# A change to a kernel

A Trainium2 kernel in Tile. Each change is traced through the code before it is run; then its result is given, and at the end why.

## The inputs

From the reference program:

~~~python
D_MODEL = 1024
BATCH = 1
SEQ = 2048
DEPTH = 2
GRID_W = 64
CTX_LEN = 256
N_EVEN = (DEPTH + 1) // 2
N_ODD = DEPTH // 2
NORM_EPS = 1e-6
SSD_WIDTH = D_MODEL
SSD_HEAD_DIM = 64
SSD_HEADS = SSD_WIDTH // SSD_HEAD_DIM
SSD_GROUPS = 4
SSD_STATE = 128
SSD_CONV = 5
SSD_CHUNK = 128
CONV_CH = SSD_WIDTH + 2 * SSD_GROUPS * SSD_STATE
S5_WIDTH = D_MODEL // 2
S5_GROUP = 16
S5_GROUPS = S5_WIDTH // S5_GROUP
S5_STATE = 64
DT_MIN = 1e-3
DT_MAX = 1e-1
EVEN_CUTS = [SSD_WIDTH, SSD_WIDTH + CONV_CH, SSD_WIDTH + CONV_CH + 2 * SSD_HEADS,
             SSD_WIDTH + CONV_CH + 2 * SSD_HEADS + S5_WIDTH]
EVEN_IN = EVEN_CUTS[-1] + S5_WIDTH
EVEN_OUT = SSD_WIDTH + S5_WIDTH
ATTN_HEAD_DIM = 64
ATTN_Q_HEADS = D_MODEL // ATTN_HEAD_DIM
ATTN_KV_HEADS = 4
ATTN_Q_BLOCK = 128
Q_W = ATTN_Q_HEADS * ATTN_HEAD_DIM
KV_W = ATTN_KV_HEADS * ATTN_HEAD_DIM
ODD_CUTS = [Q_W, Q_W + KV_W, Q_W + 2 * KV_W]
ODD_IN = 2 * Q_W + 2 * KV_W
ROPE_PAIRS = ATTN_HEAD_DIM // 4
ROPE_THETA = 10000.0
~~~

The reference program's inputs, by name, type and shape:

~~~text
x: float32 [1, 2048, 1024]
c: float32 [1, 1024]
ctx: float32 [1, 256, 1024]
c_ctx: float32 [1024]
ada_w: float32 [2, 1024, 3072]
ada_b: float32 [2, 3072]
ev_w_in: float32 [1, 1024, 4128]
ev_conv_w: float32 [1, 2048, 5]
ev_conv_b: float32 [1, 2048]
ev_dt_bias: float32 [1, 2, 16]
ev_a_log: float32 [1, 2, 16]
ev_d_ssd: float32 [1, 16]
ev_ssd_norm: float32 [1, 1024]
ev_lam_re: float32 [1, 2, 32, 64]
ev_lam_im: float32 [1, 2, 32, 64]
ev_log_step: float32 [1, 2, 32]
ev_b_re: float32 [1, 32, 64, 16]
ev_b_im: float32 [1, 32, 64, 16]
ev_c_re: float32 [1, 2, 32, 16, 64]
ev_c_im: float32 [1, 2, 32, 16, 64]
ev_d_s5: float32 [1, 512]
ev_glu_w: float32 [1, 512, 512]
ev_glu_b: float32 [1, 512]
ev_w_out: float32 [1, 1536, 1024]
od_w_in: float32 [1, 1024, 2560]
od_q_gain: float32 [1, 64]
od_k_gain: float32 [1, 64]
od_w_out: float32 [1, 1024, 1024]
final_gain: float32 [1024]
~~~

## The kernel

This version passes the check below. Parts that the changes do not touch are left out, as marked.

~~~python
import math
from contextlib import ExitStack
import concourse.bass as bass
import concourse.tile as tile
from concourse import mybir
from concourse._compat import with_exitstack
from concourse.masks import make_identity
F32 = mybir.dt.float32
F32R = mybir.dt.float32r
F16 = mybir.dt.float16
BF16 = mybir.dt.bfloat16
AF = mybir.ActivationFunctionType
# ... lines 13 to 16 left out
P = 128
DM = 1024
KC = DM // P
T = 2304
# ... lines 21 to 25 left out
        self.ctx, self.tc, self.nc, self.I, self.S = ctx, tc, tc.nc, I, S
def sub_lo(eng, lo, full, hi):
    eng.tensor_tensor(out=lo, in0=full, in1=hi.bitcast(F32), op=ALU.subtract)
def mm3(nc, ps, ah, al, bh, bl, n, first=True, last=True):
    for k in range(n):
        nc.tensor.matmul(ps, ah(k), bh(k), start=first and k == 0, stop=False)
        nc.tensor.matmul(ps, ah(k), bl(k), start=False, stop=False)
        nc.tensor.matmul(ps, al(k), bh(k), start=False, stop=last and k == n - 1)
def rms_rstd(E, pool, x, width, tag, junk):
    nc = E.nc
    ss = pool.tile([P, 1], F32, tag=tag + "s", name=tag + "s")
    nc.scalar.activation(out=junk, in_=x, func=AF.Square, accum_out=ss)
    r = pool.tile([P, 1], F32, tag=tag + "r", name=tag + "r")
    nc.gpsimd.tensor_scalar(out=r, in0=ss, scalar1=1.0 / width, scalar2=EPS, op0=ALU.mult, op1=ALU.add)
    nc.gpsimd.tensor_tensor(out=r, in0=r, in1=E.mhalf, op=ALU.pow)
    return r
# ... lines 42 to 46 left out
def modulation(E, parts, width, pool, wps, bufs=2, psbufs=1, ahead=None, bank=None):
    nc, I, S = E.nc, E.I, E.S
    jobs = [dict(layer=l, c=c, col=col) for l, c0, c1, col in parts for c in range(c0, c1, width)]
    n = width // P
    def fetch(j):
        J = jobs[j]
        J["w"] = pool.tile([P, KC, width], F32, tag="adaw", name="adaw", bufs=bufs)
        b, o = divmod(J["c"], 512)
        for ks in (slice(0, KC // 2), slice(KC // 2, KC)):
# ... lines 56 to 63 left out
    def rows(J):
        J["m"] = pool.tile([2, width], F32, tag="modr", name="modr")
        nc.scalar.activation(out=J["m"], in_=J["ps"][0:2, :width], func=AF.Copy)
        c = J["c"] - 2 * DM
        if c >= 0:
            nc.sync.dma_start(out=S["gate"][J["layer"], :, c:c + width], in_=J["m"])
    def turn(J):
        if J["c"] < 2 * DM:
            J["pt"] = wps.tile([P, 4, 2], F32, tag="modt", name="modt", bufs=1)
            for k in range(n):
                nc.tensor.transpose(J["pt"][:, k, :], J["m"][:, k * P:(k + 1) * P], E.ident[0:2, 0:2])
    def store(J):
        if J["c"] < 2 * DM:
            a, k0 = divmod(J["c"] // P, KC)
            nc.vector.tensor_scalar(out=J["col"][:, a, k0:k0 + n], in0=J["pt"][:, :n], scalar1=float(a), scalar2=None,
# ... lines 79 to 89 left out
def late_modulation(E, pool, wps, bank):
    return modulation(E, [(0, 2 * DM, 3 * DM, None), (1, 0, 3 * DM, E.col1)], 256, pool, wps, bank=bank)
def even_projections(E, last):
    nc, I, S, tc = E.nc, E.I, E.S, E.tc
    v, gp = nc.vector, nc.gpsimd
    NT = T // P
    with ExitStack() as ctx:
# ... lines 97 to 103 left out
        tps = ctx.enter_context(tc.tile_pool(name="ev_tp", bufs=3, space=PSUM, reuse_waits="tile"))
# ... lines 105 to 112 left out
        def split(blk):
            wh = wpool.tile([P, KC, P], F32R, tag="wh", name="wh", bufs=4)
            wl = wpool.tile([P, KC, P], F32R, tag="wl", name="wl", bufs=4)
            for h, r in enumerate(raw.pop(blk)):
                ks = slice(h * KC // 2, (h + 1) * KC // 2)
                nc.scalar.activation(out=wh[:, ks], in_=r, func=AF.Copy)
# ... lines 119 to 131 left out
        def to_natural(pool, src, dst, t0, n, c0):
# ... lines 133 to 136 left out
            o = pool.tile([P, 512], F32, tag="nat", name="nat")
# ... lines 138 to 141 left out
        with tc.tile_pool(name="ev_st", bufs=2, reuse_waits="tile") as st:
            X = {}
            def load(ti, queue=nc.sync):
                x = st.tile([P, DM], F32, tag="x", name="x", bufs=3)
# ... lines 146 to 148 left out
            def norm(ti):
                x = X[ti]
                r = rms_rstd(E, st, x, DM, "nx", st.tile([P, 512], F32, tag="nat", name="junk").bitcast(BF16))
                v.tensor_scalar(out=x, in0=x, scalar1=r, scalar2=None, op0=ALU.mult)
            def transposed(ti, q):
                i, t = where[ti]
                s = 1 if i == 0 else 0
                tk = slice(t * P, (t + 1) * P)
                x = X[ti]
                ks = slice(4 * q, 4 * q + 4)
                pt = tps.tile([P, 512], F32, tag="tp", name="tp")
                for k in range(4):
                    nc.tensor.transpose(pt[:, k * P:(k + 1) * P], x[:, (4 * q + k) * P:(4 * q + k + 1) * P], E.ident)
                a = st.tile([P, 4, P], F32, tag="a", name="a")
                for k in range(4):
                    kk = 4 * q + k
                    nc.scalar.activation(out=a[:, k], in_=pt[:, k * P:(k + 1) * P], func=AF.Identity,
# ... lines 166 to 178 left out
            def prepare(n):
                nonlocal ready
                for _ in range(n):
                    if ready < 2 * NT:
                        ti, q = divmod(ready, 2)
# ... lines 184 to 190 left out
            for i, (t0, n) in enumerate(TB):
                for blk in range(4):
# ... lines 193 to 200 left out
                    o = st.tile([P, 512], F32, tag="act", name="act")
                    nc.scalar.activation(out=o[:, :n], in_=ps[:, :n], func=AF.Copy)
                    nc.sync.dma_start(out=S["uT"][blk * P:(blk + 1) * P, t0:t0 + n], in_=o[:, :n])
                    later.append(lambda o=o, t0=t0, n=n, blk=blk: to_natural(st, o, S["un"], t0, n, blk * P))
# ... lines 205 to 211 left out
        def halo(r, n, prev):
            if prev is None:
# ... lines 214 to 234 left out
        def time_step_weights():
# ... lines 236 to 238 left out
            nc.scalar.activation(out=w[0], in_=dr, func=AF.Copy)
# ... lines 240 to 242 left out
        for cb in range(16):
            w = W.pop(cb + 4)
            prev = None
            for i, (t0, n) in enumerate(TB):
# ... lines 247 to 255 left out
                nc.scalar.activation(out=r[:, 2:2 + n], in_=ps[:, :n], func=AF.Copy)
# ... lines 257 to 263 left out
        for i in (2, 1, 0, 4, 3):
# ... lines 265 to 267 left out
            o = cpool.tile([P, 512], F32, tag="act", name="act", bufs=4) if i != 3 else last
# ... lines 269 to 271 left out
    return lambda: nc.sync.dma_start(out=S["dtT"][:, TB[3][0]:TB[3][0] + TB[3][1]], in_=last[0:32])
NCH = T // P
BORDER = [1, 0] + list(range(NCH - 1, 1, -1))
def ssd_prepare(E, sp, bank):
    nc, I, S = E.nc, E.I, E.S
# ... lines 277 to 336 left out
    v.tensor_tensor(out=fl(q), in0=fl(x), in1=fl(lnd), op=ALU.subtract)
# ... lines 338 to 340 left out
    for d in range(2):
# ... lines 342 to 345 left out
        pt = bank()[:, :W1]
        nc.tensor.matmul(pt, ones[:, 2], f1(la), start=True, stop=True)
        yield
        v.tensor_tensor(out=f1(q), in0=pt, in1=f1(x), op=ALU.subtract)
        nc.scalar.activation(out=f1(e), in_=pt, func=AF.Exp)
# ... lines 351 to 353 left out
    v.tensor_tensor(out=fl(lnd), in0=fl(lnd), in1=fl(x), op=ALU.subtract)
# ... lines 355 to 374 left out
    def tile(self, i, shape, dt, name):
        return self.pool.tile(shape, dt, tag=f"g{i}", name=name)
# ... lines 377 to 385 left out
def gate_weights(nc, slots, engines, dst, src, c0):
# ... lines 387 to 394 left out
    for k in range(0, n, 2):
        hi, lo = [w[k // 2] for w in dst]
        fetch(k + 2)
        raw = raws.pop(0)
        nc.scalar.activation(out=hi, in_=raw, func=AF.Copy)
        sub_lo(engines[k // 2 % len(engines)], lo, raw, hi)
# ... lines 401 to 403 left out
def ssd(E, keep, slots):
    nc, I, S, tc = E.nc, E.I, E.S, E.tc
    v, gp = nc.vector, nc.gpsimd
    NBK = 256
    hv = lambda t: t.rearrange("p (h q) -> p h q", q=64)
    with ExitStack() as outer:
# ... lines 410 to 423 left out
        def split_chunk(a, c):
            nc.scalar.activation(out=AH[:, c % 2], in_=a, func=AF.Copy)
# ... lines 426 to 437 left out
        def load_decays(h, pool):
            c, j = divmod(h, 2)
# ... lines 440 to 447 left out
        def mask(h, d):
            c, j = divmod(h, 2)
# ... lines 450 to 453 left out
        def decays(h, d, i0=0, i1=8):
            c, j = divmod(h, 2)
# ... lines 456 to 458 left out
        def both(h):
            c, j = divmod(h, 2)
# ... lines 461 to 467 left out
        def decay(d, c, sin):
            s = xq.tile([P, 1024], F32, tag="s", name="s")
            if sin is not None:
# ... lines 471 to 473 left out
        def state(psum, b, xw, s, first, j):
            ps = psum.tile([P, 512], F32, tag="st", name="st")
# ... lines 476 to 479 left out
            sl = slice(j * 512, (j + 1) * 512)
            if first:
# ... lines 482 to 484 left out
        with ExitStack() as ctx:
            wp = ctx.enter_context(tc.tile_pool(name="sg_w", bufs=1, reuse_waits="tile"))
            sp = ctx.enter_context(tc.tile_pool(name="sg_s", bufs=1, reuse_waits="tile"))
# ... lines 488 to 490 left out
            tps = ctx.enter_context(tc.tile_pool(name="sg_t", bufs=2, space=PSUM, reuse_waits="tile"))
            sps = ctx.enter_context(tc.tile_pool(name="sg_p", bufs=2, space=PSUM, reuse_waits="tile"))
# ... lines 493 to 499 left out
            def load_s5(n):
                tb = slice(n * NBK, (n + 1) * NBK)
# ... lines 502 to 512 left out
            NB_ = T // NBK
            ORDER = list(reversed(range(NB_)))
# ... lines 515 to 525 left out
            def gate_unit(n, o, gT):
                ps = mps.tile([P, 512], F32, tag="mm", name="mm")
                os_ = slice(o * P, (o + 1) * P)
# ... lines 529 to 533 left out
            def activate(n):
# ... lines 535 to 539 left out
                for q in range(2):
                    pt = tps.tile([P, 512], F32, tag="tp", name="tp")
                    for k in range(2):
                        for t in range(2):
                            nc.tensor.transpose(pt[:, (2 * k + t) * P:(2 * k + t + 1) * P],
                                                YT[n][t][:, (2 * q + k) * P:(2 * q + k + 1) * P], E.ident)
                    for k in range(2):
                        kk = 2 * q + k
                        v.scalar_tensor_tensor(out=uT[:, kk], in0=uT[:, kk], scalar=cols[:, kk:kk + 1],
                                               in1=pt[:, k * NBK:(k + 1) * NBK], op0=ALU.mult, op1=ALU.add)
                    ks = slice(2 * q, 2 * q + 2)
# ... lines 551 to 561 left out
                for x, t, r, ks in ge:
                    v.scalar_tensor_tensor(out=x, in0=t, scalar=1.0, in1=x, op0=ALU.add, op1=ALU.mult)
                    nc.scalar.activation(out=yh[:, ks], in_=uT[:, ks], func=AF.Copy)
                    sub_lo(v, yl[:, ks], uT[:, ks], yh[:, ks])
                    yield
            def glu_unit(n, o, gT, out_):
                yh, yl = GLU[n]
                ps = mps.tile([P, 512], F32, tag="mm", name="glu")
                os_ = slice(o * P, (o + 1) * P)
# ... lines 571 to 590 left out
            def sweep_step():
# ... lines 592 to 596 left out
                for j in range(2):
                    state(sps, b, xw, s, sb[0] is None, j)
# ... lines 599 to 631 left out
            for i, n in enumerate(ORDER):
                ahead = lambda j: ORDER[i + j] if i + j < NB_ else None
                gT = sp.tile([P, 4, NBK], F32, tag="gT", name="gT")
                act = activate(n)
                pre = ahead_steps() if i == NB_ - 1 else iter(())
                if i:
                    next(act)
                    if ahead(1) is not None:
                        load_s5(ahead(1))
                for o in range(4):
# ... lines 642 to 655 left out
                    if 2 < i < NB_ - 1 and o == 0:
# ... lines 657 to 660 left out
                if ahead(1) is not None:
                    split_block(ahead(1))
                if ahead(2) is not None:
# ... lines 664 to 677 left out
        with ExitStack() as ctx:
# ... lines 679 to 682 left out
            psum = ctx.enter_context(tc.tile_pool(name="so_p", bufs=2, space=PSUM, reuse_waits="tile"))
# ... lines 684 to 697 left out
            def norm(c):
                C[c]["r"] = rms_rstd(E, yz, C[c]["y"], DM, "yr", C[c]["z"])
# ... lines 700 to 708 left out
            def weights(h):
                c, j = divmod(h, 2)
# ... lines 711 to 734 left out
            def across(c, j, sf):
                D = C[c]
                for d, st in ((0, sf), (1, D["sb"])):
                    if st is None:
                        continue
                    po = psum.tile([P, 512], F32, tag="yo", name="yo")
                    for gg in range(2):
                        g = 2 * j + gg
                        nc.tensor.matmul(po[:, gg * 256:(gg + 1) * 256], D["cT"][:, g], st[:, g * 256:(g + 1) * 256],
# ... lines 744 to 768 left out
            for h in range(NH + 1):
                c, j = divmod(h, 2)
# ... lines 771 to 782 left out
                for u in {NH - 3: (h, h + 1), NH - 2: (h + 1,)}.get(h, (h,)):
                    if 2 < u < NH and h < NH - 1:
                        z_unit(*divmod(u, 2))
# ... lines 786 to 791 left out
                for t in TY.pop(h - 1, ()):
                    cc, jj = divmod(h - 1, 2)
# ... lines 794 to 808 left out
                if live:
                    pd = inner(c, j)
                    if c + 1 < NCH:
                        state(stp, C[c]["b"], C[c]["xw"], SF[c + 1], SF[c] is None, j)
# ... lines 813 to 828 left out
NK = T // 16
# ... lines 830 to 854 left out
def cmul(eng, outr, outi, ar, ai, br, bi, t0, t1):
# ... lines 856 to 860 left out
    tt(out=outr, in0=outr, in1=t0, op=ALU.subtract)
# ... lines 862 to 871 left out
def s5_parameters(E):
    nc, I, S, tc = E.nc, E.I, E.S, E.tc
    v = nc.vector
    with tc.tile_pool(name="s5p", bufs=1, reuse_waits="tile") as sp:
# ... lines 876 to 878 left out
        lr, li, st, ph, r, q = mk("lr"), mk("li"), mk("st"), mk("ph"), mk("r"), mk("q")
        nc.sync.dma_start(out=lr, in_=I["lam_re"])
        nc.sync.dma_start(out=li, in_=I["lam_im"])
        nc.sync.dma_start(out=st, in_=I["log_step"])
# ... lines 883 to 890 left out
        exp_accurate(nc, sp, st, st, [P, NG])
        v.tensor_tensor(out=ph, in0=li, in1=st, op=ALU.mult)
        v.tensor_tensor(out=st, in0=lr, in1=st, op=ALU.mult)
        exp_accurate(nc, sp, st, st, [P, NG])
# ... lines 895 to 902 left out
        sn, cs = mk("sn"), mk("cs")
        nc.scalar.activation(out=sn, in_=r, func=AF.Sin)
        nc.scalar.activation(out=cs, in_=r, func=AF.Sin, scale=0.5)
        v.tensor_tensor(out=cs, in0=cs, in1=cs, op=ALU.mult)
        v.tensor_scalar(out=cs, in0=cs, scalar1=-2.0, scalar2=1.0, op0=ALU.mult, op1=ALU.add)
        ar, ai = PWr[:, 1], PWi[:, 1]
        v.tensor_tensor(out=ar, in0=st, in1=cs, op=ALU.mult)
        v.tensor_tensor(out=ai, in0=st, in1=sn, op=ALU.mult)
# ... lines 911 to 922 left out
        v.tensor_tensor(out=f_i, in0=t0, in1=t1, op=ALU.subtract)
# ... lines 924 to 934 left out
        F, B = slice(0, 64), slice(64, P)
        for w, pb, pc in ((PWr, R["PBr"], R["PCr"]), (PWi, R["PBi"], R["PCi"])):
            v.tensor_copy(pb[F], w[F, 0:16][:, ::-1])
            v.tensor_copy(pb[B], w[B, 0:16])
            v.tensor_copy(pc[F], w[F, 0:17][:, ::-1])
# ... lines 940 to 947 left out
def s5(E, finish, slots):
    nc, I, S, tc = E.nc, E.I, E.S, E.tc
    NB = NG // 8
    F, B = slice(0, 64), slice(64, P)
    v, gp = nc.vector, nc.gpsimd
    with ExitStack() as ctx:
        pp = ctx.enter_context(tc.tile_pool(name="s5par", bufs=1, reuse_waits="tile"))
        RT = pp.tile([P, sum(w for _, w in S5R[2:])], F32, tag="RT", name="RT")
        R = s5_views(RT, S5R[2:])
        uT = pp.tile([P, NG, 2, NK], F32, tag="s5uT", name="s5uT")
        V = pp.tile([P, NK + 1, 2, NG], F32, tag="s5V", name="s5V")
        ctx.enter_context(tc.manual_schedule())
        def ctable(pr, pi, xr, xi, n, conj, o_r, o_i, tile_, engines):
# ... lines 961 to 969 left out
            er.tensor_tensor(out=o_r, in0=o_r, in1=t, op=ALU.add if conj else ALU.subtract)
# ... lines 971 to 973 left out
            ei.tensor_tensor(out=o_i, in0=o_i, in1=t2, op=ALU.subtract if conj else ALU.add)
        with tc.tile_pool(name="s5a", bufs=2, reuse_waits="tile") as sa, tc.tile_pool(name="s5b", bufs=3, space=PSUM, reuse_waits="tile") as bps:
            first = sum(w for _, w in S5R[:4])
            R0 = sa.tile([P, first], F32, tag="R0", name="R0", bufs=1)
            nc.sync.dma_start(out=R0, in_=S["s5r"][:, :first])
            R0 = s5_views(R0, S5R[:4])
            U, US, BM, UV = {}, {}, {}, {}
            def load_u(bt):
                if bt < NB:
                    c0 = P * bt
                    U[bt] = [sa.tile([n, 16, P], F32, tag="u" + c, name="u" + c) for c, n in (("l", P), ("c", KCTX))]
                    for t, rows in zip(U[bt], (slice(NCTX, None), slice(0, NCTX))):
                        nc.sync.dma_start(out=t, in_=S["un"][rows, c0:c0 + P].rearrange("(k s) c -> k s c", s=16))
            def by_group(bt):
                if bt < NB:
                    US[bt] = []
                    for c, t in zip("lc", U.pop(bt)):
                        w = sa.tile([t.shape[0], 8, 16, 16], F32, tag="us" + c, name="us" + c)
                        nc.scalar.activation(out=w, in_=t.rearrange("k s (g j) -> k g s j", j=16), func=AF.Copy)
                        US[bt].append(w.rearrange("k g s j -> k g (s j)"))
                        yield
            def tables_b(j, engines):
                if j < NG // 4:
                    sl = slice(4 * j, 4 * j + 4)
# ... lines 998 to 1000 left out
            def front_u(g):
                if g < NG:
                    us, gl = US[g // 8], g % 8
                    pu = bps.tile([P, 2, NK], F32, tag="pu", name="pu")
                    for sb in range(2):
                        bs = slice(sb * P, (sb + 1) * P)
                        nc.tensor.transpose(pu[:, sb, 0:KCTX], us[1][:, gl, bs], E.ident[:KCTX, :KCTX])
                        nc.tensor.transpose(pu[:, sb, KCTX:], us[0][:, gl, bs], E.ident)
                    v.tensor_copy(uT[:, g], pu)
            def front_b(g):
                if g < NG:
                    pb = bps.tile([P, 2, 2, P], F32, tag="pb", name="pb")
                    for ri, t in enumerate(BM[g // 4]):
                        for sb in range(2):
                            nc.tensor.transpose(pb[:, ri, sb], t[:, g % 4, sb * 8:sb * 8 + 8].rearrange("p s j -> p (s j)"), E.ident)
                    UV[g] = slots.tile(6 + g % 3, [P, 2, 2, P], F32, "bT")
                    nc.scalar.activation(out=UV[g], in_=pb, func=AF.Copy)
            def chunk_inputs(g):
                bT = UV.pop(g)
                pv = bps.tile([P, 2, NK], F32, tag="pv", name="pv", bufs=2)
                for ri in range(2):
                    for sb in range(2):
                        nc.tensor.matmul(pv[:, ri], bT[:, ri, sb], uT[:, g, sb], start=(sb == 0), stop=(sb == 1))
                vo = lambda a, lo, hi: V[a, lo:hi, :, g].rearrange("p k r -> p r k")
                nc.scalar.activation(out=vo(F, 1, NK + 1), in_=pv[F], func=AF.Copy)
                v.tensor_copy(vo(B, 1, KCTX + 1)[:, :, ::-1], pv[B, :, 0:KCTX])
                v.tensor_copy(vo(B, KCTX + 1, NK + 1)[:, :, ::-1], pv[B, :, KCTX:])
# ... lines 1028 to 1062 left out
        def load_tt(g, tt=None):
            if tt is None:
# ... lines 1065 to 1073 left out
        def own_chunk(g):
            py = ps.tile([P, 2, NK], F32, tag="pu", name="py")
# ... lines 1076 to 1078 left out
            nc.scalar.activation(out=uT[:, g], in_=py, func=AF.Copy)
        AHEAD = dict(zip(range(OWN0, NK - 1, 7), [*range(0, 20, 2), 17, *range(20, 28, 2)]))
        EARLY = set(AHEAD.values())
        with tc.tile_pool(name="s5s", bufs=2, reuse_waits="tile") as ss:
# ... lines 1083 to 1085 left out
            def inputs(q):
                for n, t in zip(("bbr", "bbi"), L48):
                    for a, o in ((F, 0), (B, 16), (slice(0, P), 32)):
                        nc.scalar.activation(out=t[a, :, o:o + 16], in_=R[n][a, 4 * q:4 * q + 4], func=AF.Copy)
            def tables(q):
                sl = slice(4 * q, 4 * q + 4)
# ... lines 1092 to 1094 left out
            def tables_mm(q):
                for g in (0, 2):
                    Q = ss.tile([48, 2, 272], F32, tag="Q", name="Q", bufs=2)
                    for gl in range(2):
                        pq = ps.tile([48, 272], F32, tag="pv", name="pq")
                        for ri in range(2):
                            nc.tensor.matmul(pq, L48[ri][:, g + gl], fl(CT[q][ri][:, g + gl], 0, 17), start=(ri == 0), stop=(ri == 1))
                        nc.scalar.activation(out=Q[:, gl], in_=pq, func=AF.Copy)
# ... lines 1103 to 1109 left out
            mods = late_modulation(E, ss, mps, lambda: ps.tile([P, 512], F32, tag="pb", name="modps"))
# ... lines 1111 to 1133 left out
        steps = ssd_prepare(E, ctx.enter_context(tc.tile_pool(name="ssd_p", bufs=1, reuse_waits="tile")),
                            lambda: ps.tile([P, 288], F32, tag="pv", name="prep"))
        def states(q):
            H = sy.tile([P, 2, 4, NK], F32, tag="H", name="H")
            hin = lambda a, lo, hi, ri: V[a, lo:hi, ri, 4 * q:4 * q + 4].rearrange("p k g -> p g k")
            HQ[q] = H
            for ri in range(2):
                nc.scalar.activation(out=H[F, ri], in_=hin(F, 0, NK, ri), func=AF.Copy)
# ... lines 1142 to 1144 left out
        def outputs(g):
            q, gl = divmod(g, 4)
            H = HQ[q]
            py = ps.tile([P, 2, NK], F32, tag="pu", name="py")
# ... lines 1149 to 1157 left out
            else:
                nc.scalar.activation(out=yT, in_=py, func=AF.Copy)
            return yT
        def back(g, yT):
            q, gl = divmod(g, 4)
# ... lines 1163 to 1165 left out
            po = ps.tile([P, 2, 2, P], F32, tag="pb", name="po")
# ... lines 1167 to 1169 left out
            cs = slice(gl * 16, gl * 16 + 16)
            v.tensor_copy(yl[:, :, cs][:, ::-1], po[:, 0].rearrange("p a (t i) -> p (a t) i", i=16))
            nc.scalar.activation(out=yc[:, :, cs][:, ::-1], in_=po[0:KCTX, 1].rearrange("p a (t i) -> p (a t) i", i=16), func=AF.Copy)
# ... lines 1173 to 1178 left out
        def gate_parts():
            hi, lo = E.w1
# ... lines 1181 to 1185 left out
            def split(k):
                for i, w in enumerate(E.w1):
                    w.append(slots.part(2 + 2 * k + i))
                nc.scalar.activation(out=hi[k], in_=raws[k], func=AF.Copy)
                sub_lo(gp, lo[k], raws[k], hi[k])
# ... lines 1191 to 1202 left out
        E.w1, E.a = ([], []), []
# ... lines 1204 to 1211 left out
        for g in range(NG):
# ... lines 1213 to 1228 left out
            if prev:
                back(*prev)
            prev = cur
        back(*prev)
        for _ in steps:
            pass
NQH, NKV, HD = 16, 4, 64
def split_raw(nc, eng, hi, lo, raw):
    nc.scalar.activation(out=hi, in_=raw, func=AF.Copy)
    sub_lo(eng, lo, raw, hi)
def even_output_odd_projections(E, finish, keep):
    nc, I, S, tc = E.nc, E.I, E.S, E.tc
    v, gp = nc.vector, nc.gpsimd
    NT = T // P
    with ExitStack() as ctx:
        tp = ctx.enter_context(tc.tile_pool(name="od_r", bufs=2, reuse_waits="tile"))
        sp = ctx.enter_context(tc.tile_pool(name="od_s", bufs=2, reuse_waits="tile"))
        mps = ctx.enter_context(tc.tile_pool(name="od_p", bufs=5, space=PSUM, reuse_waits="tile"))
        tps = ctx.enter_context(tc.tile_pool(name="od_t", bufs=3, space=PSUM, reuse_waits="tile"))
# ... lines 1248 to 1251 left out
        def load_e(i):
            Y[i] = sp.tile([P, DM], F32, tag="h", name="y")
# ... lines 1254 to 1259 left out
        def load_x(i):
            X[i] = xp.tile([P, DM], F32, tag="x", name="x")
            c0 = i * P - NCTX
            nc.sync.dma_start(out=X[i], in_=I["ctx"][i * P:(i + 1) * P, :] if c0 < 0 else I["x"][c0:c0 + P, :])
        def split_s5(i):
            ch, cl, o = AB[i][2:]
            nc.scalar.activation(out=ch, in_=o, func=AF.Copy)
            sub_lo(gp, cl, o, ch)
        def transpose_y(i, q):
# ... lines 1269 to 1271 left out
            pt = tps.tile([P, 512], F32, tag="tp", name="tp")
            for k in range(4):
                kk = 4 * q + k
                nc.tensor.transpose(pt[:, k * P:(k + 1) * P], Y[i][:, kk * P:(kk + 1) * P], E.ident)
            ks = slice(4 * q, 4 * q + 4)
            p4 = pt.rearrange("p (k t) -> p k t", t=P)
            nc.scalar.activation(out=AB[i][0][:, ks], in_=p4, func=AF.Copy)
# ... lines 1279 to 1298 left out
        def fetch_w(b, k, tag):
            if tag is None:
# ... lines 1301 to 1317 left out
        def split_e(j):
# ... lines 1319 to 1324 left out
            for i in range(2):
                g = cols[:, k + i:k + i + 1]
                nc.scalar.activation(out=eh[:, i], in_=raw[:, i], func=AF.Copy, scale=g)
                v.scalar_tensor_tensor(out=el[:, i], in0=raw[:, i], scalar=g, in1=eh[:, i].bitcast(F32),
                                       op0=ALU.mult, op1=ALU.subtract)
        def gains():
            for i, n in enumerate(("q_gain", "k_gain")):
# ... lines 1332 to 1334 left out
                sw = lambda a: a.rearrange("p (x y c) -> p x y c", x=2, y=2)
                gp.tensor_scalar(out=sw(gn[:, i, 1]), in0=sw(gn[:, i, 0])[:, :, ::-1], scalar1=1.0, scalar2=None, op0=ALU.mult)
# ... lines 1337 to 1342 left out
        def residual(i, c, po):
            cs = slice(c * 512, (c + 1) * 512)
            g = gate[1 if i * P < NCTX else 0]
            t = tp.tile([P, 512], F32, tag="t1", name="t", bufs=3)
            v.tensor_tensor(out=t, in0=po, in1=g[:, cs], op=ALU.mult)
            gp.tensor_tensor(out=X[i][:, cs], in0=X[i][:, cs], in1=t, op=ALU.add)
# ... lines 1349 to 1359 left out
        def rotate(ps, nh, tab, ss):
# ... lines 1361 to 1363 left out
            if tab is None:
# ... lines 1365 to 1374 left out
        def store_split(t1, nb, dh, dl, r0, c0, eng=nc.sync):
            pt = tps.tile([P, 512], F32, tag="tp", name="tp")
            for b in range(nb):
                nc.tensor.transpose(pt[:, b * P:(b + 1) * P], t1[:, b * P:(b + 1) * P], E.ident)
            w = nb * P
            hi = tp.tile([P, 512], F32R, tag="qh", name="qh", bufs=1)
            lo = tp.tile([P, 512], F32R, tag="ql", name="ql", bufs=1)
            nc.scalar.activation(out=hi[:, :w], in_=pt[:, :w], func=AF.Copy)
            sub_lo(v, lo[:, :w], pt[:, :w], hi[:, :w])
            def store():
                for d, t in ((dh, hi), (dl, lo)):
                    eng.dma_start(out=d[r0:r0 + w, c0:c0 + P].rearrange("(b p) t -> p b t", p=P),
                                  in_=t[:, :w].bitcast(F32).rearrange("p (b t) -> p b t", t=P))
            if eng is nc.sync:
# ... lines 1389 to 1392 left out
        def load(ti):
            x = sp.tile([P, DM], F32, tag="h", name="h")
            nc.sync.dma_start(out=x, in_=S["h"][ti * P:(ti + 1) * P, :])
            cs = None
            if ti * P >= NCTX:
                cs = tp.tile([P, 2, HD], F32, tag="cs", name="cs", bufs=1)
                nc.sync.dma_start(out=cs, in_=I["rope"][ti * P - NCTX:(ti + 1) * P - NCTX])
            XS[ti] = (x, cs)
        def prepare_norm(ti):
            x, cs = XS[ti]
# ... lines 1403 to 1406 left out
            r = rms_rstd(E, tp, x.rearrange("p (k c) -> p k c", c=P), DM, "hr", al)
            v.tensor_scalar(out=x, in0=x, scalar1=r, scalar2=None, op0=ALU.mult)
            AS[ti] = (ah, al)
            if cs is not None:
                tabs = tp.tile([P, 2, 2, HD], F32, tag="tabs", name="tabs")
                for i in range(2):
                    gp.tensor_tensor(out=tabs[:, i], in0=cs, in1=gn[:, i], op=ALU.mult)
                TABS[ti] = tabs
        def prepare_transpose(ti, q):
# ... lines 1416 to 1418 left out
            pt = tps.tile([P, 512], F32, tag="tp", name="tp")
            for k in range(4):
                kk = 4 * q + k
                nc.tensor.transpose(pt[:, k * P:(k + 1) * P], x[:, kk * P:(kk + 1) * P], E.ident)
            a = sp.tile([P, 4, P], F32, tag="t2", name="a")
            for k in range(4):
                kk = 4 * q + k
                v.tensor_scalar(out=a[:, k], in0=pt[:, k * P:(k + 1) * P], scalar1=E.col1[:, 1, kk, s:s + 1],
                                scalar2=E.col1[:, 0, kk, s:s + 1], op0=ALU.mult, op1=ALU.add)
            ks = slice(4 * q, 4 * q + 4)
            nc.scalar.activation(out=ah[:, ks], in_=a, func=AF.Copy)
# ... lines 1430 to 1463 left out
        for s_ in (1, 0):
            gate[s_] = ep.tile([P, DM], F32, tag=f"gate{s_}", name=f"gate{s_}")
            nc.sync.dma_start(out=gate[s_], in_=S["gate"][0, s_:s_ + 1].broadcast_to([P, DM]))
# ... lines 1467 to 1532 left out
        for ti in range(NT):
# ... lines 1534 to 1551 left out
            nc.scalar.activation(out=o, in_=ps[:, 256:512], func=AF.Copy)
# ... lines 1553 to 1573 left out
            for b in range(2):
                ps = proj(b)
                run_later(LATE)
                ss = head_norm(ps, 8)
                t1 = rotate(ps, 8, TABS[ti][:, 0], ss)
                later.append(lambda t1=t1, b=b, c0=c0, queue=queue: store_split(
                    t1, 4, S["qh"], S["ql"], b * 512, c0, queue))
                if b == 0 and ti + 1 < NT:
                    prepare_transpose(ti + 1, 0)
                if ti == FIRST:
                    for k in range(0, 4, 2):
                        split_w(4, 4 * b + k, v)
                if ti + 1 == NT:
                    next(scale, None)
            for b in range(2):
                ps = proj(3 + b)
                run_later(0 if b else LATE)
                o = tp.tile([P, 512], F32, tag="t1", name="so", bufs=3)
                nc.scalar.activation(out=o, in_=ps, func=AF.Silu)
                queue.dma_start(out=S["sg"][c0:c0 + P, b * 512:(b + 1) * 512], in_=o)
                if b == 0 and ti + 1 < NT:
                    prepare_transpose(ti + 1, 1)
# ... lines 1596 to 1604 stand in the diff
VPOOL = (0, 2)
LOGP = 12 * math.log(2.0)
NS = T // P
SBANKS = [(0, 512), (512, 512), (1024, 512), (1536, 512), (2048, 256)]
def value_scale(E, pool, spool, psum, vm):
    nc = E.nc
    v = nc.vector
    m = pool.tile([P, 2], F32, tag="vm2", name="m")
    v.tensor_reduce(out=m[:, 0:1], in_=vm[:, 0], axis=AX.X, op=ALU.max)
    v.tensor_reduce(out=m[:, 1:2], in_=vm[:, 1], axis=AX.X, op=ALU.min)
    v.scalar_tensor_tensor(out=m[:, 0:1], in0=m[:, 1:2], scalar=-1.0, in1=m[:, 0:1], op0=ALU.mult, op1=ALU.max)
    one = spool.tile([1, P], F32, tag="vo", name="one", bufs=1)
    nc.gpsimd.memset(one, 1.0)
    yield
    pt = psum.tile([P, 512], F32, tag="tp", name="vt")
    nc.tensor.transpose(pt[0:1, 0:P], m[:, 0:1], E.ident)
    mm = pool.tile([1, 4], F32, tag="vmm", name="mm")
    v.tensor_reduce(out=mm[:, 0:1], in_=pt[0:1, 0:P], axis=AX.X, op=ALU.max)
    v.tensor_scalar(out=mm[:, 0:1], in0=mm[:, 0:1], scalar1=1e-30, scalar2=1e30, op0=ALU.max, op1=ALU.min)
    i32 = mybir.dt.int32
    v.tensor_scalar(out=mm[:, 1:2].bitcast(i32), in0=mm[:, 0:1].bitcast(i32), scalar1=23, scalar2=23,
                    op0=ALU.logical_shift_right, op1=ALU.logical_shift_left)
# ... lines 1627 to 1630 left out
    pb = psum.tile([P, 512], F32, tag="tp", name="vb")
    nc.tensor.matmul(pb[:, 0:2], one, mm[:, 2:4], start=True, stop=True)
    v.tensor_copy(E.vscale, pb[:, 0:2])
def odd_attention(E, out):
    nc, I, S, tc = E.nc, E.I, E.S, E.tc
    v, gp = nc.vector, nc.gpsimd
    with ExitStack() as ctx:
        kp = ctx.enter_context(tc.tile_pool(name="at_k", bufs=2, side="right", reuse_waits="tile"))
        sp = ctx.enter_context(tc.tile_pool(name="at_l", bufs=2, reuse_waits="tile"))
        vp = ctx.enter_context(tc.tile_pool(name="at_v", bufs=1, reuse_waits="tile"))
        pp = ctx.enter_context(tc.tile_pool(name="at_x", bufs=2, reuse_waits="tile"))
        wp = ctx.enter_context(tc.tile_pool(name="at_w", bufs=1, reuse_waits="tile"))
        sps = ctx.enter_context(tc.tile_pool(name="at_s", bufs=1, space=PSUM, reuse_waits="tile"))
        tps = ctx.enter_context(tc.tile_pool(name="at_t", bufs=3, space=PSUM, reuse_waits="tile"))
        ctx.enter_context(tc.manual_schedule())
        QB, QR, SG = {}, {}, {}
        def load_q(j):
            qt, kv = divmod(j, 4)
            qc = slice(qt * P, (qt + 1) * P)
            Q = []
            for n in ("qh", "ql"):
                t = kp.tile([P, 4, P], F32R, tag=n, name=n)
                src = S[n][kv * 256:(kv + 1) * 256, qc].rearrange("(h d) t -> d h t", d=HD)
# ... lines 1654 to 1658 left out
        KS = [(kp if kv < 2 else sp).tile([P, T], F32R, tag=f"KS{kv}", name=f"KS{kv}", bufs=1) for kv in range(NKV)]
        zero = kp.tile([P, 1], F32, tag="zero", name="zero", bufs=1)
        gp.memset(zero, 0.0)
        V2 = vp.tile([P, NS, NKV, 130], F16, tag="V2", name="V2")
        gp.memset(V2[:, :, :, 64:65], 1.0)
        W = {}
        fg = sp.tile([P, DM], F32, tag="fg", name="fg", bufs=1)
        gate = sp.tile([P, DM], F32, tag="h", name="gate", bufs=1)
        def load_keys(kv):
            for i, n in enumerate(("kh", "kl")):
                nc.sync.dma_start(out=KS[kv][64 * i:64 * i + 64].bitcast(F32), in_=S[n][kv * HD:(kv + 1) * HD, :])
        RAWV = vp.tile([P, 4 * KC, 256], F32, tag="wl", name="vraw")
        def load_values():
            for c in range(0, NS, 3):
                nc.sync.dma_start(out=RAWV[:, c:c + 3], in_=S["v"][c * P:(c + 3) * P].rearrange("(c p) e -> p c e", p=P))
        def values(i):
            cs = slice(3 * i, 3 * i + 3)
            x = RAWV[:, cs].rearrange("p c (k d) -> p (c k) d", d=HD)
            vv = V2[:, cs].rearrange("p c k e -> p (c k) e")
            nc.scalar.activation(out=vv[:, :, 0:64], in_=x, func=AF.Copy, scale=E.vscale[:, 0:1])
            if i in VPOOL:
                gp.tensor_scalar(out=x, in0=x, scalar1=E.vscale[:, 0:1], scalar2=0.0, op0=ALU.mult, op1=ALU.add)
                gp.tensor_tensor(out=vv[:, :, 65:129], in0=x, in1=vv[:, :, 0:64], op=ALU.subtract)
            else:
                v.scalar_tensor_tensor(out=vv[:, :, 65:129], in0=x, scalar=E.vscale[:, 0:1], in1=vv[:, :, 0:64],
                                       op0=ALU.mult, op1=ALU.subtract)
        OW = {}
        def out_weights(u, b):
            n = u - 1
            k, half = divmod(n, 2)
            if b == 1 and half == 1 and 0 <= k + 1 < KC:
                OW[k + 1] = sp.tile([P, DM], F32, tag=("oh", "ol")[k % 2], name="wr", bufs=1)
                nc.sync.dma_start(out=OW[k + 1], in_=I["od_wo"][:, k + 1])
            if b == 1 and n == 0:
                for w in ("wh", "wl"):
                    W[w] = (wp if w == "wh" else vp).tile([P, KC, DM], F32R, tag=w, name=w)
            if b == 3 and 0 < n <= 2 * KC:
                kk, h = divmod(n - 1, 2)
                cs = slice(h * 512, h * 512 + 512)
                split_raw(nc, v, W["wh"][:, kk, cs], W["wl"][:, kk, cs], OW[kk][:, cs])
            if b == 3 and 0 <= n < 2 * KC:
                cs = slice(half * 512, half * 512 + 512)
                gp.tensor_tensor(out=OW[k][:, cs], in0=OW[k][:, cs], in1=gate[:, cs], op=ALU.mult)
        QT = [None] * 16
        UN = {}
        NB_ = len(SBANKS)
        todo, small = [], []
        def unit(u):
            return u // 16, (u // 4) % 4, u % 4
        def s_step(u, b):
            qt, kv, hh = unit(u)
            if b == 0:
                if hh == 0 and u // 4 + 1 < 64:
                    load_q(u // 4 + 1)
                UN[u] = dict(mx=kp.tile([P, 8], F32, tag="mx", name="mx", bufs=4),
                             st=pp.tile([P, T], F32, tag="st", name="st", bufs=3))
            st, mx = UN[u]["st"], UN[u]["mx"]
            Q = QB[u // 4]
            c0, n = SBANKS[b]
            ps = sps.tile([P, 512], F32, tag="s", name="s", bufs=3)
            for i in range(2):
                nc.tensor.matmul(ps[:, :n], Q[i][:, hh], KS[kv][:, c0:c0 + n], start=(i == 0), stop=(i == 1))
            v.tensor_tensor_reduce(out=st[:, c0:c0 + n], in0=ps[:, :n], in1=zero.to_broadcast([P, n]), scale=1.0,
                                   scalar=NEG if b == 0 else mx[:, b - 1:b], op0=ALU.add, op1=ALU.max,
                                   accum_out=mx[:, b:b + 1])
            if b == NB_ - 1:
                v.tensor_scalar(out=mx[:, 6:7], in0=mx[:, 4:5], scalar1=-1.0, scalar2=LOGP, op0=ALU.mult, op1=ALU.add)
        def exp_step(u, b):
            if b not in EXPS:
                return
# ... lines 1729 to 1734 stand in the diff
            pt = tps.tile([P, 512], F32, tag="tp", name="tp")
            for k in range(n // P):
                if k == n // P - 1:
                    between()
# ... lines 1739 to 1776 stand in the diff
                QR[kv % 2] = sp.tile([P, 4, 130], F32, tag="r", name="r")
            R = QR[kv % 2]
            nc.scalar.activation(out=R[:, hh, 0:129], in_=pv[:, 0:129], func=AF.Copy)
            if hh == 3:
                oc = QT[qt][:, kv * 256:(kv + 1) * 256].rearrange("p (h d) -> p h d", d=HD)
                rs = sp.tile([P, 4, 1], F32, tag="rs", name="rs")
                v.reciprocal(rs, R[:, :, 64:65])
                v.tensor_scalar(out=rs, in0=rs, scalar1=E.vscale[:, 1:2], scalar2=None, op0=ALU.mult)
                of = QT[qt][:, kv * 256:(kv + 1) * 256]
                sgk = SG[qt][:, kv * 256:(kv + 1) * 256]
                small.extend([
                    lambda: gp.tensor_tensor(out=oc, in0=R[:, :, 0:64], in1=R[:, :, 65:129], op=ALU.add),
                    lambda: gp.tensor_tensor(out=oc, in0=oc, in1=rs.to_broadcast([P, 4, HD]), op=ALU.mult),
                    lambda: gp.tensor_tensor(out=of, in0=of, in1=sgk, op=ALU.mult)])
            del UN[u]
            if u % 16 == 15:
                todo.extend(finish(qt))
        def finish(qt):
            qc = slice(qt * P, (qt + 1) * P)
            o = QT[qt]
            F = {}
            def tr(q):
                if q == 0:
                    F["h"] = sp.tile([P, DM], F32, tag="h", name="h", bufs=1)
                    nc.sync.dma_start(out=F["h"], in_=S["h"][NCTX + qt * P:NCTX + (qt + 1) * P, :])
                    F["oh"] = sp.tile([P, KC, P], F32R, tag="oh", name="oh", bufs=1)
                    F["ol"] = sp.tile([P, KC, P], F32R, tag="ol", name="ol", bufs=1)
                pt = tps.tile([P, 512], F32, tag="tp", name="tp")
                for k in range(4):
                    kk = 4 * q + k
                    nc.tensor.transpose(pt[:, k * P:(k + 1) * P], o[:, kk * P:(kk + 1) * P], E.ident)
                ks = slice(4 * q, 4 * q + 4)
                p4 = pt.rearrange("p (k t) -> p k t", t=P)
                nc.scalar.activation(out=F["oh"][:, ks], in_=p4, func=AF.Copy)
                sub_lo(v, F["ol"][:, ks], p4, F["oh"][:, ks])
            def mm(c, k):
                cs = slice(c * 512, (c + 1) * 512)
                if k == 0:
                    F["po"] = sps.tile([P, 512], F32, tag="s", name="po", bufs=3)
                po, oh, ol = F["po"], F["oh"], F["ol"]
                wh, wl = W["wh"][:, k, cs], W["wl"][:, k, cs]
                nc.tensor.matmul(po, oh[:, k], wh, start=(k == 0), stop=False)
                nc.tensor.matmul(po, oh[:, k], wl, start=False, stop=False)
                nc.tensor.matmul(po, ol[:, k], wh, start=False, stop=(k == KC - 1))
# ... lines 1821 to 1833 stand in the diff
        last = NU * NB_
        load_keys(0)
        load_values()
        for kv in range(1, NKV):
# ... lines 1838 to 1862 stand in the diff
                todo.pop(0)()
        while small:
            small.pop(0)()
        while todo:
            todo.pop(0)()
SCRATCH = {
    "aT": (KC, P, T), "uT": (512, T), "un": (T, 512), "xn": (T, 1024), "bn": (T, 512),
    "bT": (512, T), "cT": (512, T), "dtT": (32, T),
    "gate": (2, 2, DM), "acs": (2, NCH, 16, P), "y": (T, 1024), "sb": (NCH, P, 1024), "s5o": (512, T),
    "ssdr": (P, 4, 2 * NCH * 16), "E": (NG, 16, ESZ), "s5r": (P, sum(w for _, w in S5R)), "y5": (T, 512), "h": (T, 1024),
    "qh": (1024, 2048), "ql": (1024, 2048), "kh": (256, T), "kl": (256, T), "v": (T, 256), "sg": (2048, 1024),
}
@with_exitstack
def tile_hybrid(ctx, tc, I, out, phases=None, preload=None, dumps=None):
    nc = tc.nc
    on = lambda p: phases is None or p in phases
    dpool = ctx.enter_context(tc.tile_pool(name="scratch", bufs=1, space=DRAM, reuse_waits="tile"))
    S = {k: dpool.tile(list(s), F32, tag=k, name=k) for k, s in SCRATCH.items()}
    for k, ap in (preload or {}).items():
        nc.sync.dma_start(out=S[k], in_=ap)
    E = Env(ctx, tc, I, S)
    const = ctx.enter_context(tc.tile_pool(name="const", bufs=1, reuse_waits="tile"))
    E.const = const
    E.ident = const.tile([P, P], F32, tag="ident", name="ident")
    make_identity(nc, E.ident)
    E.mhalf = const.tile([P, 1], F32, tag="mhalf", name="mhalf")
    nc.gpsimd.memset(E.mhalf, -0.5)
    E.vscale = const.tile([P, 2], F32, tag="vscale", name="vscale")
    E.sc = const.tile([P, KC, 2], F32, tag="sc", name="sc")
    E.col0 = const.tile([P, 2, KC, 2], F32, tag="col0", name="col0")
    E.col1 = const.tile([P, 2, KC, 2], F32, tag="col1", name="col1")
    nc.sync.dma_start(out=E.sc, in_=I["cc"])
    nc.scalar.activation(out=E.sc, in_=E.sc, func=AF.Silu)
    with ExitStack() as start:
# ... lines 1897 to 1902 left out
        if on("M"):
            steps = modulation(E, [(0, 0, 2 * DM, E.col0)], 512, mp, mps, 4, 2, 2)
# ... lines 1905 to 1910 left out
    with tc.tile_pool(name="dts", bufs=1, side="right", reuse_waits="tile") as dts:
# ... lines 1912 to 1914 left out
        slots = Slots(early.enter_context(tc.tile_pool(name="slots", bufs=1, reuse_waits="tile")))
# ... lines 1916 to 1919 left out
    if on("N") and not on("S"):
        with tc.tile_pool(name="mod_s", bufs=2, reuse_waits="tile") as mp, tc.tile_pool(name="mod_p", bufs=2, space=PSUM, reuse_waits="tile") as mps:
            for f in late_modulation(E, mp, mps):
                f()
    if on("B") and not on("S"):
        with tc.tile_pool(name="pr_s", bufs=1, reuse_waits="tile") as mp, tc.tile_pool(name="pr_p", bufs=2, space=PSUM, reuse_waits="tile") as mps:
            for _ in ssd_prepare(E, mp, lambda: mps.tile([P, 288], F32, tag="pv", name="prep")):
                pass
    with ExitStack() as keep:
        last = ssd(E, keep, slots) if on("B") else [lambda: None] * 3
        early.close()
        if on("C"):
            even_output_odd_projections(E, last, keep)
        else:
            for f in last:
                f()
    if on("F"):
# ... lines 1937 to 1949 left out
def _prep(inputs):
# ... lines 1951 to 1975 left out
    L["ev_cols"] = np.concatenate([f["ev_d_s5"][0].reshape(4, P), f["ev_glu_b"][0].reshape(4, P),
                                   f["ev_ssd_norm"][0].reshape(8, P)]).T
# ... lines 1978 to 1993 left out
    arrays, I = {}, {}
    for name, a in _prep(inputs).items():
        arrays[f"in_{name}_dram"] = a
        I[name] = nc.dram_tensor(f"in_{name}_dram", a.shape, mybir.dt.from_np(a.dtype), kind="ExternalInput").ap()
# ... lines 1998 to 2002 left out
~~~

## The check

Each version is built for the chip and then run in the instruction-level simulator with its race detector on. The run must end, and the outputs must be finite and agree with the reference within bounds. A version can fail by a data race, a semaphore race, a deadlock, NaN or inf, wrong values, a read of memory that it has not written, or a refusal by the build. The simulator fills memory that was never written with NaN and refuses most reads of bytes that still belong to an earlier tile. Tile gives a tile its slot at its first write; tiles of one tag take their slots in the order in which the code first writes them, while other ready work may be reordered; a deadlock over slots is found when the kernel is built. The race detector takes semaphore waits and drains, with what follows from them, as order. Queue order serves between TensorE's matmuls and transposes, except in the row-tile case below; on another engine it does not order a compute instruction's write after an earlier compute instruction's read, whatever the distance. It also counts as data races, when nothing orders them, two engines on one PSUM bank and 32-partition quadrant, reads included; two matmuls from different row tiles of one tiling mode into one bank and quadrant; and two Pool instructions in which different Q7 cores both read or both write the same 16 partitions, the cores being counted from each operand's start partition. A wait on an engine's compute instruction covers its earlier compute instructions. Most reads of SBUF or PSUM bytes last written under another tensor's name are refused, padding included.

## Change 1, to the kernel above

~~~diff
--- before.py
+++ after.py
@@ -1596,9 +1596,9 @@
         run_later()
         nc.scalar.activation(out=tp.tile([P, 8], F32, tag="ss", name="e", bufs=3)[:, 0:1], in_=E.mhalf[:, 0:1], func=AF.Exp)
 NEG = -3.4e38
-POOL_BANKS = (0, 2)
-EXPS = {1: (0, 1024), 4: (1024, 1280)}
-PVD, HB = 4, 8
+EXPS = {0: (0, 1024), 2: (1024, 1280)}
+DW, DB, NSTEP = 1024, 2, 1
+HB = 4
 SMALLB = (1, 3)
 VSTEP = 5
 LATE = 1
@@ -1729,6 +1729,19 @@
             st, mx = UN[u]["st"], UN[u]["mx"]
             c0, n = EXPS[b]
             nc.scalar.activation(out=st[:, c0:c0 + n], in_=st[:, c0:c0 + n], func=AF.Exp, bias=mx[:, 6:7])
+        def n_step(u, b):
+            if b == NSTEP:
+                UN[u]["nat"] = pp.tile([P, 2, DW], F16, tag="nat", name="nat", bufs=2)
+            nat = UN[u]["nat"]
+            k = b - NSTEP
+            if k < DW // 512:
+                cs = slice(k * 512, (k + 1) * 512)
+                p = UN[u]["st"][:, cs]
+                gp.tensor_scalar(out=nat[:, 0, cs], in0=p, scalar1=1.0, scalar2=0.0, op0=ALU.mult, op1=ALU.add)
+                gp.tensor_tensor(out=nat[:, 1, cs], in0=p, in1=nat[:, 0, cs], op=ALU.subtract)
+            else:
+                UN[u]["T"] = pp.tile([P, 2 * DW // P, P], F16, tag="T", name="T", bufs=2)
+                nc.sync.dma_start_transpose(out=UN[u]["T"], in_=nat.rearrange("p a c -> p (a c)"))
         def t_step(u, b, between):
             st = UN[u]["st"]
             c0, n = SBANKS[b]
@@ -1739,38 +1752,36 @@
                 nc.tensor.transpose(pt[:, k * P:(k + 1) * P], st[:, c0 + k * P:c0 + (k + 1) * P], E.ident)
             hi = pp.tile([P, 512], F16, tag="hi", name="hi", bufs=HB)
             lo = pp.tile([P, 512], F16, tag="lo", name="lo", bufs=HB)
-            if b in POOL_BANKS:
-                p = pp.tile([P, 512], F32, tag="p", name="p")
-                nc.scalar.activation(out=p[:, :n], in_=pt[:, :n], func=AF.Copy)
-                gp.tensor_scalar(out=hi[:, :n], in0=p[:, :n], scalar1=1.0, scalar2=0.0, op0=ALU.mult, op1=ALU.add)
-                gp.tensor_tensor(out=lo[:, :n], in0=p[:, :n], in1=hi[:, :n], op=ALU.subtract)
-            else:
-                nc.scalar.activation(out=hi[:, :n], in_=pt[:, :n], func=AF.Copy)
-                v.tensor_tensor(out=lo[:, :n], in0=pt[:, :n], in1=hi[:, :n], op=ALU.subtract)
+            nc.scalar.activation(out=hi[:, :n], in_=pt[:, :n], func=AF.Copy)
+            v.tensor_tensor(out=lo[:, :n], in0=pt[:, :n], in1=hi[:, :n], op=ALU.subtract)
             UN[u][b] = (hi, lo)
         def pv_step(u, b):
             qt, kv, hh = unit(u)
-            if b == 0:
+            if b == DB:
                 UN[u]["pv"] = sps.tile([P, 130], F32, tag="pv", name="pv", bufs=2)
             pv = UN[u]["pv"]
-            hi, lo = UN[u][b]
             c0, n = SBANKS[b]
             for k in range(n // P):
                 c = c0 // P + k
-                cs = slice(k * P, (k + 1) * P)
-                sw = c > 0 and k == n // P - 1
-                for w in (1, 0) if sw else (0, 1):
+                if b < DB:
+                    hi, lo = [UN[u]["T"][:, i * (DW // P) + c, :] for i in range(2)]
+                else:
+                    hi, lo = [t[:, k * P:(k + 1) * P] for t in UN[u][b]]
+                first = b == DB and k == 0
+                end = b == DB - 1 and k == n // P - 1
+                for w in (0, 1) if first else (1, 0) if k == n // P - 1 else (0, 1):
                     if w == 0:
-                        nc.tensor.matmul(pv[:, 0:129], hi[:, cs], V2[:, c, kv, 0:129], start=(c == 0), stop=(c == NS - 1))
+                        nc.tensor.matmul(pv[:, 0:129], hi, V2[:, c, kv, 0:129], start=first, stop=end)
                     else:
-                        nc.tensor.matmul(pv[:, 0:65], lo[:, cs], V2[:, c, kv, 0:65], start=False, stop=False)
+                        nc.tensor.matmul(pv[:, 0:65], lo, V2[:, c, kv, 0:65], start=False, stop=False)
         def pv_end(u, b):
             qt, kv, hh = unit(u)
-            if b < NB_ - 1:
+            if b != DB - 1:
                 return
             pv = UN[u]["pv"]
+            if u % 16 == 3:
+                QT[qt] = sp.tile([P, DM], F32, tag="o", name="o", bufs=1)
             if u % 16 == 0:
-                QT[qt] = sp.tile([P, DM], F32, tag="o", name="o")
                 SG[qt] = sp.tile([P, DM], F32, tag="sg", name="sg", bufs=1)
                 nc.sync.dma_start(out=SG[qt], in_=S["sg"][qt * P:(qt + 1) * P, :])
             if hh == 0:
@@ -1821,13 +1832,13 @@
                 if k == KC - 1:
                     v.tensor_tensor(out=F["h"][:, cs], in0=po, in1=F["h"][:, cs], op=ALU.add)
             def norm():
-                F["r"] = rms_rstd(E, sp, F["h"], DM, "fr", o)
+                F["r"] = rms_rstd(E, sp, F["h"].rearrange("p (k c) -> p k c", c=P), DM, "fr", F["oh"])
             def end(c):
                 h, cs = F["h"], slice(c * 512, (c + 1) * 512)
                 v.scalar_tensor_tensor(out=h[:, cs], in0=h[:, cs], scalar=F["r"], in1=fg[:, cs], op0=ALU.mult, op1=ALU.mult)
                 if c:
                     nc.sync.dma_start(out=out[qc, :], in_=h)
-            return ([lambda: None] * 4 + [lambda q=q: tr(q) for q in range(2)]
+            return ([lambda: None] * 2 + [lambda q=q: tr(q) for q in range(2)]
                     + [lambda c=c, k=k: mm(c, k) for c in range(2) for k in range(KC)]
                     + [norm, lambda: end(0), lambda: end(1)])
         NU = 256
@@ -1838,25 +1849,30 @@
             load_keys(kv)
         nc.sync.dma_start(out=gate, in_=S["gate"][1, 0:1].broadcast_to([P, DM]))
         nc.sync.dma_start(out=fg, in_=I["final_gain"].broadcast_to([P, DM]))
-        for i in range(-2 * NB_, last + PVD + 2):
+        TSTEP = {0: 2, 1: 3, 2: 4}
+        PVSTEP = {0: (1, 0), 1: (1, 1), 2: (0, 2), 3: (0, 3), 4: (0, 4)}
+        for i in range(-2 * NB_, last + 3):
             u, b = divmod(i, NB_)
             if 0 <= i + VSTEP < NS // 3:
                 values(i + VSTEP)
             out_weights(u, b)
             if i + 2 * NB_ < last:
                 s_step(u + 2, b)
-            pvs = [divmod(j, NB_) for j in ((i - PVD - 1, i - PVD) if i % 2 else ()) if 0 <= j < last]
+            back, pb = PVSTEP[b]
+            pu = u - back if 0 <= u - back < NU else None
             def products():
-                for j in pvs:
-                    pv_step(*j)
-            if 0 <= i < last:
-                t_step(u, b, products)
+                if pu is not None:
+                    pv_step(pu, pb)
+            if 0 <= u < NU and b in TSTEP:
+                t_step(u, TSTEP[b], products)
             else:
                 products()
-            for j in pvs:
-                pv_end(*j)
-            if 0 <= i + NB_ < last:
+            if pu is not None:
+                pv_end(pu, pb)
+            if 0 <= u + 1 < NU:
                 exp_step(u + 1, b)
+                if NSTEP <= b <= NSTEP + DW // 512:
+                    n_step(u + 1, b)
             if small and b in SMALLB:
                 small.pop(0)()
             if todo and i % 3 == 0:
~~~

### Trace

**Step 1. Hunks in order.**
- Constants: `POOL_BANKS` and `PVD` go. `EXPS` keys become 0 and 2, `DW, DB, NSTEP = 1024, 2, 1`, and `HB = 4`.
- `n_step` is new: F16 tiles `nat` and `T` in pool `pp`, two Pool ops per 512 columns, then one DMA transpose on sync.
- `t_step` loses the Pool branch and tile `p`.
- `pv_step` takes banks 0 and 1 from `T` and opens its PSUM group at bank 2. `pv_end` fires at bank 1. `QT` (tag `o`) drops to bufs=1 and is made at `u % 16 == 3`.
- `norm` uses `F["oh"]` as junk. `finish` has 2 empty entries instead of 4.
- Main loop: `TSTEP`, `PVSTEP`, range end `last + 3`, and the `n_step` call.

**Step 2. Is exp ordered before its readers?** `exp_step(u + 1, 0)` runs at loop point (u,0). Its scores and `mx[:, 6:7]` were finished by `s_step` at (u-1,4). `n_step(u+1)` reads columns 0..511 at (u,1) and 512..1023 at (u,2), after the exp of 0..1023. Columns 1024..2303 are exponentiated at (u,2), and `t_step` reads them at (u+1,0..2). Each read follows its write.

**Step 3. Transpose shapes.** `nat.rearrange("p a c -> p (a c)")` is [128, 2048] F16 and `T` is [128, 16, 128]. Block `i * 8 + c` holds the transposed columns of chunk c, hi for i=0 and lo for i=1, which matches `UN[u]["T"][:, i * (DW // P) + c, :]` for c = 0..7. The dtype has 2 bytes, the issuer is sync (HWDGE), the destination is SBUF and the partition count, 128, is a multiple of 16, all of which the Trainium skill's DMA page requires. The same page warns of two transposing streams in flight together. Every transpose printed here is on sync, so there is one stream.

**Step 4. Slots of the new tiles.** `nat(u)` is first written at (u-1,1). Its slot was `nat(u-2)`, last read by the transpose issued at (u-3,3). `T(u)` is written at (u-1,3), and `T(u-2)` was last read by `pv_step` at (u-1,1). `st(u+2)` takes the slot of `st(u-1)`, last read at (u-1,2). `hi`/`lo` are made at (u,0), (u,1), (u,2) and read at (u,2), (u,3), (u,4): three live against 4 slots. All of these hold.

**Step 5. PSUM group.** At (u,2), bank 2 comes first. At k=0 the order is (0,1), so the hi product with `start=True` covers columns 0..128 before the lo product adds to 0..64. Banks 3 and 4 follow at (u,3) and (u,4), bank 0 at (u+1,0), and bank 1 at (u+1,1). There k=3 takes lo and then hi with `stop=True`. All 18 chunks are visited once. `pv(u+1)` is made at (u+1,2), after `pv(u)` ends. The group is sound.

**Step 6. Ends of the loop.** For i=-10..-6, u=-2 and only scores run. For u=-1, exp and `n_step` serve unit 0, and `pu` is -2 or -1, hence None. A middle trip u=100, b=0 does `t_step(100, 2)` and `pv_step(99, 0)`. At i=1280 and 1281, `pu` is 255 with banks 0 and 1. At 1282, `pu=256` becomes None. Nothing is left over.

**Step 7. `QT` with one buffer.** The new `o` is first written by a small lambda after the pv_end of unit 16q+3. The old one must be past `tr(1)`. `finish` is queued four units earlier, 20 iterations, and `tr(1)` is the fourth pop, at most 11 iterations after. `norm` no longer touches `o`. The last smalls of unit 15 pop at i=81, 83 and 86.

**Step 8. When does the first `tr(0)` run?** `pv_end(15, 1)` is at u=16, b=1, so i=81, and it extends `todo`. Pops follow `i % 3 == 0`: an empty entry at 81, an empty one at 84, and `tr(0)` at 87. In the old code bank 4 of unit 15 was j=79, handled at i=83. Its four empty entries popped at 84, 87, 90 and 93, and `tr(0)` at 96. The start therefore moves nine iterations earlier.

**Step 9. Do the slots that `tr(0)` claims stand free at i=87?** It makes `h`, `oh` and `ol`, each in `sp` with bufs=1.
- `h`: shared with `gate`, whose last use is the multiply at n=15, b=3: u=16, i=83. That is before 87.
- `ol`: shared with `OW[6]` (k=5, `("oh", "ol")[1]`). It is last split at n=14, u=15, i=78. That is before too.
- `oh`: shared with `OW[7]`, made with k=6 and `("oh", "ol")[0]` at n=13, u=14, i=71. Its splits come from `if b == 3 and 0 < n <= 2 * KC` with `kk, h = divmod(n - 1, 2)`. n=15 gives (7,0) at i=83. n=16 gives (7,1) at u=17, b=3, i=88.

So `split_raw(..., OW[7][:, 512:1024])` stands at i=88, one iteration after `F["oh"]` is first written at i=87.

**Step 10. What follows from that order?** The first write of `F["oh"]` is `nc.scalar.activation(out=F["oh"][:, ks], in_=p4, ...)`. It needs the only `oh` slot, which is released only after every accessor of `OW[7]`. One accessor is the `nc.scalar.activation(out=hi, in_=raw, ...)` inside `split_raw` at i=88. That is on the same ScalarE, later in program order. The pool section runs under `tc.manual_schedule()`, so the written order is taken as the engine's order. ScalarE is a strict FIFO by the Trainium skill's TensorE page: the i=87 write waits for the i=88 read queued behind it. The VectorE half, `sub_lo` of `OW[7]`, waits on the blocked activation too. The cycle closes without any timing condition. Only a scheduler that pulls the i=88 split forward would escape, and `manual_schedule` speaks against that.

**Step 11. Remaining places.** `norm` writes its junk to `F["oh"]`, a [P, 8, 128] tile matching `F["h"]` rearranged. It comes after the last `mm`, so its values are no longer needed. The 23 `todo` entries take 69 iterations of 80. For later query tiles no `OW` is live, so `oh` is contended only once. On space, `nat` and `T` add 16 KiB, while `p` (4 KiB) and half of `hi`/`lo` (8 KiB), plus one `o` (4 KiB), go away. The sum is level.

**Step 12. Weighing.** The dataflow of the new transpose path holds, and the group order and tails are right. The fault is the shortened delay in `finish`: the `oh` slot is requested at i=87 while `OW[7]` is still to be read at i=88 on the same engine. That is certain for the written order and would be met at the build, before any run. The forecast is a deadlock over the `oh` slot.

Verdict before the run: it deadlocks (chance of passing: 8 in 100).

### Result

The version deadlocked.

~~~text
DeadlockException: Deadlock detected!
Tile oh_23019 (needed by I-23026, InstActivation from kernel.py::1821) is waiting for a slot of tag 'oh' (without tag= or offset=, a tile's tag is its name) of pool 'at_l' (bufs=1); all of that tag's slots are held by wr_22664.
Tile s_23090 (needed by I-23091, InstMatmult from kernel.py::1720) is waiting for a slot of tag 's' (without tag= or offset=, a tile's tag is its name) of pool 'at_s' (bufs=3); all of that tag's slots are held by s_23030, s_23044, s_23061.
If the tiles on a line above must be live at the same time, raise bufs= for their tag or give some of them another tag.
  line 2015, in kernel: with _tile.TileContext(nc) as tc:
~~~

## Trying a fix

Steps 9 and 10 found it: `oh_23019` is `F["oh"]`, awaited by activation I-23026, and the holder `wr_22664` is `OW[7]`. The `s_23090` line follows from the stall. The claim must come after i=88; a third empty entry places it at i=90.

~~~diff
--- before.py
+++ after.py
@@ -1839,5 +1839,5 @@
                 if c:
                     nc.sync.dma_start(out=out[qc, :], in_=h)
-            return ([lambda: None] * 2 + [lambda q=q: tr(q) for q in range(2)]
+            return ([lambda: None] * 3 + [lambda q=q: tr(q) for q in range(2)]
                     + [lambda c=c, k=k: mm(c, k) for c in range(2) for k in range(KC)]
                     + [norm, lambda: end(0), lambda: end(1)])
~~~

Empties pop at i=81, 84 and 87 and `tr(0)` at 90, after the last split of `OW[7]` at 88. `tr(1)` at 93 still precedes the next `QT` at 101. The 24 entries end at 150, before `finish` queues again at 161, and no space is added. The risk left is a later fault, perhaps in the transpose path or in its values, that the build's refusal hid. Chance of passing: 82 in 100.

The patched version passed the check.

The run confirms that with a third empty entry the build gets past the `oh` claim, and that nothing behind it fails the check; the patched version was not run on a chip. The patch cures the fault through the written order and adds no wait instruction. It gives up one of the two entries that the change had cut, so `finish` ends three iterations later. The transpose path stays as the change made it.

## Why change 1 failed

The deciding rule is that a tile takes its slot at its first write, which waits until the slot is free. It deadlocks when a use that must come before the release stands behind that write in the same engine's queue, whose order `tc.manual_schedule()` fixes here, or depends on it. That the slot is taken at the first write, and that it was still held, come from the check's text and the message; the order on ScalarE comes from the printed code, which stands under `tc.manual_schedule()`.

Before change 1 the same lines were protected by four empty entries and by a later end of unit 15 (i=83), which together put `tr(0)` at i=96.

On a chip. The build stops while the instructions are being ordered, so no program exists and nothing reaches a chip.

The trace in hindsight. Steps 8 to 10 decided it, and their numbers recount. The 23 entries, the 16 KiB of space on each side and the loop ends also recount. Step 10 rested on a guess about `manual_schedule`, that the i=88 split is not pulled forward; the result bears it out. Step 10 did not foresee the message's second line, on tag `s`. The patched version bears out the closings of steps 3 to 7 as far as the check reaches.

To carry over. When a change makes work end earlier or shortens a run of delay entries, recount the iteration at which each tag's slot is next claimed. Compare it with the last use of the tile that holds that slot, including tiles made under a computed tag such as `("oh", "ol")[k % 2]`. Where `tc.manual_schedule()` fixes the engines' order, a use written after the claim deadlocks where it is queued behind the claiming write on the same engine, or depends on that write, or is queued on another engine behind work that depends on it; elsewhere the write may just wait.
